# A change to a kernel

A Trainium2 kernel in Tile. Each change is traced through the code before it is run; then its result is given, and at the end why.

## The inputs

From the reference program:

~~~python
D_MODEL = 1024
BATCH = 1
SEQ = 512
DEPTH = 1
CHUNK = 64
CONV_WIDTH = 31
CONV_DIM = D_MODEL
RWKV_DIM = D_MODEL
RWKV_HEAD = 64
RWKV_HEADS = RWKV_DIM // RWKV_HEAD
DECAY_LORA = 64
AAA_LORA = 64
GATE_LORA = 128
D_FF = 4 * D_MODEL
N_BRANCH = 2
RMS_EPS = 1e-6
LN_EPS = 1e-5
GN_EPS = 64e-5
RWKV_COLS = 3 * RWKV_DIM + DECAY_LORA + AAA_LORA + GATE_LORA
IN_COLS = 2 * CONV_DIM + RWKV_COLS + N_BRANCH * D_MODEL
kernel_name = 'hybrid_conformer_rwkv7_adaln_block'
_first_inputs = setup_inputs
_narrow_inputs = setup_inputs
~~~

The reference program's inputs, by name, type and shape:

~~~text
x: float32 [1, 512, 1024]
c: float32 [1, 1024]
w_ada: float32 [1, 1024, 6144]
b_ada: float32 [1, 6144]
g_norm1: float32 [1, 1024]
w_in: float32 [1, 1024, 7424]
conv_w: float32 [1, 31, 1024]
conv_b: float32 [1, 1024]
conv_ln_g: float32 [1, 1024]
conv_ln_b: float32 [1, 1024]
w_conv_pw: float32 [1, 1024, 1024]
b_conv_pw: float32 [1, 1024]
rwkv_mix: float32 [1, 3328]
rwkv_w0: float32 [1, 1024]
rwkv_w2: float32 [1, 64, 1024]
rwkv_a0: float32 [1, 1024]
rwkv_a2: float32 [1, 64, 1024]
rwkv_g2: float32 [1, 128, 1024]
rwkv_k_k: float32 [1, 1024]
rwkv_k_a: float32 [1, 1024]
rwkv_r_k: float32 [1, 16, 64]
rwkv_gn_g: float32 [1, 1024]
rwkv_gn_b: float32 [1, 1024]
w_rwkv_o: float32 [1, 1024, 1024]
w_out: float32 [1, 1024, 1024]
g_norm2: float32 [1, 1024]
w_ff1: float32 [1, 1024, 4096]
w_ff2: float32 [1, 4096, 1024]
g_final: float32 [1024]
~~~

## The kernel

This version passes the check below.

~~~python
from contextlib import ExitStack
import concourse.bass as bass
import concourse.tile as tile
from concourse import mybir
from concourse._compat import with_exitstack
F32 = mybir.dt.float32
F32R = mybir.dt.float32r
AF = mybir.ActivationFunctionType
ALU = mybir.AluOpType
AX = mybir.AxisListType
PSUM = bass.MemoryType.PSUM
P = 128
T = 512
D = 1024
KC = 8
C = 64
NCH = 8
TAPS = 31
PAD = TAPS - 1
KAPPA = 0.6065306597126334
VEC = {}
_n = 0
for _name, _w in (
    ("c", 8), ("b_ada", 48), ("g_norm1", 8), ("conv_b", 8), ("ln_g", 8), ("ln_b", 8), ("b_pw", 8),
    ("mix", 26), ("w0", 8), ("a0", 8), ("k_k", 8), ("k_a", 8), ("r_k", 8), ("gn_g", 8), ("gn_b", 8),
    ("g_norm2", 8), ("g_final", 8), ("conv_w", 8 * TAPS),
):
    VEC[_name] = (_n, _w)
    _n += _w
NVEC = _n
CST = {}
_n = 0
for _name, _w in (("ident", 128), ("gmask", 128), ("blk", 128), ("ones", 128), ("blk32", 32), ("e32", 128),
                  ("cmask", 512), ("sel4", 1)):
    CST[_name] = (_n, _w)
    _n += _w
NCST = _n
@with_exitstack
def tile_block(ctx: ExitStack, tc: tile.TileContext, xT, vec, cst, x0, w_ada, w_in, w2a2, g2w,
               w_pw, w_o, w_out, w_ff1, w_ff2, out, dbg=None):
    nc = tc.nc
    sb = ctx.enter_context(tc.tile_pool(name="sb", bufs=1))
    pools = {}
    ps = ctx.enter_context(tc.tile_pool(name="ps", bufs=1, space=PSUM))
    dve, act, pool, pe = nc.vector, nc.scalar, nc.gpsimd, nc.tensor
    cnt = [0]
    def nm(s):
        cnt[0] += 1
        return f"{s}{cnt[0]}"
    def t2k(shape=(P, T), dt=F32, tag="t2k", bufs=9):
        return sb.tile(list(shape), dt, name=nm(tag), tag=tag, bufs=bufs)
    def b8(dt=F32, shape=(P, 4, T)):
        return sb.tile(list(shape), dt, name=nm("b8"), tag="b8", bufs=8)
    def g8(dt=F32, shape=(P, 4, T)):
        return pools["B"].tile(list(shape), dt, name=nm("g8"), tag="g8", bufs=8)
    def psum(tag, bufs, shape=(P, T)):
        return ps.tile(list(shape), F32, name=nm(tag), tag=tag, bufs=bufs)
    def pmisc(shape=(P, T)):
        return psum("misc", 2, shape)
    vt = sb.tile([P, NVEC], F32, name="vt")
    nc.sync.dma_start(vt, vec)
    ct = sb.tile([P, NCST], F32, name="ct")
    nc.scalar.dma_start(ct, cst)
    def V(name, j=0, w=1):
        o = VEC[name][0] + j
        return vt[:, o:o + w]
    def K(name):
        o, w = CST[name]
        return ct[:, o:o + w]
    ident, gmask, blk, ones, blk32, e32, sel4 = (K(n) for n in ("ident", "gmask", "blk", "ones", "blk32", "e32", "sel4"))
    cols = sb.tile([P, 136], F32, name="cols")
    ada = cols[:, 0:48]
    mix1 = cols[:, 48:74]
    ka1 = cols[:, 74:82]
    G1 = cols[:, 82:90]
    G2 = cols[:, 90:98]
    eps = cols[:, 98:101]
    csil = cols[:, 104:112]
    for i, e in enumerate((1e-6, 1e-5, 64e-5)):
        pool.memset(eps[:, i:i + 1], e)
    act.activation(csil, V("c", 0, 8), AF.Silu)
    cs32 = sb.tile([P, KC, 32], F32, name="cs32")
    dve.tensor_copy(cs32, csil.unsqueeze(2).to_broadcast([P, KC, 32]))
    dve.tensor_scalar(mix1, V("mix", 0, 26), -1.0, 1.0, ALU.mult, ALU.add)
    dve.tensor_scalar(ka1, V("k_a", 0, 8), -1.0, 1.0, ALU.mult, ALU.add)
    def ada_part(m, half, src):
        pa = pmisc()
        for j in range(4):
            for kc in range(KC):
                q = kc % 4
                pe.matmul(pa[32 * q:32 * q + 32, j * P:(j + 1) * P], cs32[:, kc, :], src(kc, j),
                          start=kc < 4, stop=kc >= 4, tile_position=(0, 32 * q))
        row = t2k()
        act.copy(row, pa)
        pc = pmisc((P, 4))
        for j in range(4):
            pe.matmul(pc[:, j:j + 1], row[:, j * P:(j + 1) * P], sel4, start=True, stop=True)
        o = m * 8 + half * 4
        dve.tensor_tensor(ada[:, o:o + 4], pc, V("b_ada", o, 4), ALU.add)
    xt = []
    for i in range(2):
        xb = b8()
        nc.sync.dma_start(xb, xT[i * 512:(i + 1) * 512].rearrange("(k p) t -> p k t", p=P))
        xt.append(xb)
    for m in (1, 0):
        for half in range(2):
            ch = []
            for i in range(2):
                wa = b8(shape=(P, KC, 256))
                c0 = m * D + half * 512 + i * 256
                eng = nc.sync if i == 0 else nc.scalar
                eng.dma_start(wa, w_ada[:, c0:c0 + 256].rearrange("(k p) c -> p k c", p=P))
                ch.append(wa)
            ada_part(m, half, lambda kc, j: ch[j // 2][:, kc, (j % 2) * P:(j % 2) * P + P])
    dve.scalar_tensor_tensor(G1, ada[:, 8:16], 1.0, V("g_norm1", 0, 8), ALU.add, ALU.mult)
    def rms(src):
        pss = psum("ch", 2)
        for kc in range(KC):
            sq = t2k()
            act.activation(sq, src(kc), AF.Square)
            pe.matmul(pss, ones, sq, start=kc == 0, stop=kc == KC - 1)
        rt = t2k()
        act.activation(rt, pss, AF.Sqrt, scale=1.0 / D, bias=eps[:, 0:1])
        rs = t2k()
        dve.reciprocal(rs, rt)
        return rs
    def pair(al=None):
        t = [(al or b8)(F32R) for _ in range(2)]
        return lambda kc: t[kc // 4][:, kc % 4, :]
    def modulate(src, G, shift):
        rs = rms(src)
        H, L = pair(), pair()
        for kc in range(KC):
            t = t2k()
            dve.scalar_tensor_tensor(t, src(kc), G[:, kc:kc + 1], rs, ALU.mult, ALU.mult)
            act.activation(H(kc), t, AF.Identity, bias=shift[:, kc:kc + 1])
            dve.scalar_tensor_tensor(L(kc), t, shift[:, kc:kc + 1], H(kc), ALU.add, ALU.subtract)
        return H, L
    hH, hL = modulate(lambda kc: xt[kc // 4][:, kc % 4, :], G1, ada[:, 0:8])
    def dense(src, r0, c0, aH, aL, eng=None):
        raw = sb.tile([P, KC, P], F32, name=nm("raw"), tag="raw", bufs=3)
        nc.sync.dma_start(raw, src[r0:r0 + D, c0:c0 + P].rearrange("(k p) c -> p k c", p=P))
        wH = sb.tile([P, KC, P], F32R, name=nm("wH"), tag="wH", bufs=2)
        wL = sb.tile([P, KC, P], F32R, name=nm("wL"), tag="wL", bufs=2)
        act.copy(wH, raw)
        (eng or pool).tensor_tensor(wL, raw, wH, ALU.subtract)
        acc = psum("mm", 2)
        for kc in range(KC):
            pe.matmul(acc, wH[:, kc, :], aH(kc), start=kc == 0, stop=False)
            pe.matmul(acc, wH[:, kc, :], aL(kc), start=False, stop=False)
            pe.matmul(acc, wL[:, kc, :], aH(kc), start=False, stop=kc == KC - 1)
        return acc
    def w_in_block(c0):
        return dense(w_in, 0, c0, hH, hL)
    def shifted(acc, dst, j):
        act.activation(dst, acc, AF.Copy, scale=mix1[:, j:j + 1])
        dve.scalar_tensor_tensor(dst[:, 1:T], acc[:, 0:T - 1], V("mix", j), dst[:, 1:T], ALU.mult, ALU.add)
    R0 = 2 * D
    xwa = sb.tile([P, T], F32, name="xwa")
    sgx = sb.tile([P, T], F32, name="sgx")
    shifted(w_in_block(R0 + 3 * D), xwa, 24)
    act.activation(xwa[0:64, :], xwa[0:64, :], AF.Tanh)
    shifted(w_in_block(R0 + 3 * D + P), sgx, 25)
    act.activation(sgx, sgx, AF.Sigmoid)
    conv_out = [b8(), b8()]
    def conv_in(p):
        acc_b = w_in_block(D + p * P)
        sz = t2k()
        act.activation(sz, acc_b, AF.Sigmoid)
        z = sb.tile([P, PAD + T], F32, name=nm("z"), tag="z", bufs=3)
        pool.memset(z[:, 0:PAD], 0.0)
        acc_a = w_in_block(p * P)
        dve.tensor_tensor(z[:, PAD:], acc_a, sz, ALU.mult)
        return z
    def conv_taps(p, z):
        acc = psum("conv", 1)
        w = lambda j: V("conv_w", p * TAPS + j)
        act.activation(acc, z[:, 0:T], AF.Identity, scale=w(0), bias=V("conv_b", p))
        for j in range(1, TAPS):
            o = acc if j < TAPS - 1 else conv_out[p // 4][:, p % 4, :]
            dve.scalar_tensor_tensor(o, z[:, j:j + T], w(j), acc, ALU.mult, ALU.add)
    yo = [b8(), b8()]
    NB = 2
    def r3(ap):
        return ap.rearrange("p (c t) -> p c t", t=C)
    def atile(tag, shape, bufs=1):
        return pools["A"].tile(list(shape), F32, name=nm(tag), tag=tag, bufs=bufs)
    class Grp:
        pass
    def group_prep(g):
        G = Grp()
        G.AR = atile("AR", (P, NB, NCH, 2 * C))
        G.UV = atile("UV", (P, NB, NCH, 2, C))
        G.bkT = atile("bkT", (P, NB, NCH, 2, C))
        G.G = atile("G", (P, NB, 2, NCH, P))
        G.PC = atile("PC", (P, NB, NCH), 2)
        ks = []
        pss = pmisc()
        for b in range(NB):
            p = g * NB + b
            k = t2k()
            shifted(w_in_block(R0 + D + p * P), k, 8 + p)
            ks.append(k)
            sq = t2k()
            act.activation(sq, k, AF.Square, scale=V("k_k", p))
            pe.matmul(pss[32 * b:32 * b + 32, :], blk32, sq, start=True, stop=True, tile_position=(0, 32 * b))
        rn = t2k()
        act.activation(rn[0:64, :], pss[0:64, :], AF.Sqrt)
        dve.tensor_scalar(rn[0:64, :], rn[0:64, :], 1e-12, None, ALU.max)
        dve.reciprocal(rn[0:64, :], rn[0:64, :])
        for b in range(NB):
            p = g * NB + b
            k = ks[b]
            w2t = sb.tile([P, P], F32, name=nm("w2t"), tag="w2t", bufs=2)
            nc.sync.dma_start(w2t, w2a2[:, p * P:(p + 1) * P])
            pw = pmisc()
            pe.matmul(pw, w2t[0:64, :], xwa[0:64, :], start=True, stop=True)
            sg = t2k()
            act.activation(sg, pw, AF.Sigmoid, bias=V("w0", p))
            pa = pmisc()
            pe.matmul(pa, w2t[64:128, :], xwa[64:128, :], start=True, stop=True)
            a = t2k()
            act.activation(a, pa, AF.Sigmoid, bias=V("a0", p))
            cum = t2k()
            dve.tensor_tensor_scan(cum, K("cmask"), sg, 0.0, ALU.mult, ALU.add)
            Pt = atile("Pt", (P, NCH, C + 1), 2)
            pool.memset(Pt[:, :, 0:1], 1.0)
            act.activation(Pt[:, :, 1:], r3(cum), AF.Exp, scale=-KAPPA)
            pool.tensor_copy(G.PC[:, b, :], Pt[:, :, C])
            Pi = t2k()
            act.activation(Pi, cum, AF.Exp, scale=KAPPA)
            prn = pmisc()
            pe.matmul(prn, e32[32 * b:32 * b + 32, :], rn[32 * b:32 * b + 32, :], start=True, stop=True)
            kkn = t2k()
            dve.scalar_tensor_tensor(kkn, k, V("k_k", p), prn, ALU.mult, ALU.mult)
            dve.scalar_tensor_tensor(G.AR[:, b, :, 0:C], r3(kkn), -1.0, Pt[:, :, 0:C], ALU.mult, ALU.mult)
            BK = atile("BK", (P, NCH, 3 * C), 2)
            pool.tensor_tensor(kkn, kkn, a, ALU.mult)
            dve.tensor_tensor(BK[:, :, C:2 * C], r3(kkn), r3(Pi), ALU.mult)
            act.activation(a, a, AF.Identity, scale=V("k_a", p), bias=ka1[:, p:p + 1])
            kp = t2k()
            pool.tensor_tensor(kp, k, a, ALU.mult)
            dve.tensor_tensor(BK[:, :, 0:C], r3(kp), r3(Pi), ALU.mult)
            act.copy(BK[64:128, :, 2 * C:3 * C], BK[64:128, :, 0:C])
            for cq in range(2):
                pt = pmisc((P, 4, 2, C))
                for i in range(4):
                    pe.transpose(pt[:, i].rearrange("p e t -> p (e t)"), BK[:, cq * 4 + i, 0:2 * C], ident)
                cs = slice(cq * 4, cq * 4 + 4)
                act.copy(G.bkT[:, b, cs, 0, :], pt[:, :, 0, :])
                act.copy(G.bkT[0:64, b, cs, 1, :], pt[64:128, :, 1, :])
                act.copy(G.bkT[64:128, b, cs, 1, :], pt[0:64, :, 1, :])
            r = t2k()
            shifted(w_in_block(R0 + p * P), r, p)
            dve.tensor_tensor(G.AR[:, b, :, C:2 * C], r3(r), Pt[:, :, 1:], ALU.mult)
            for e in range(2):
                for cq in range(2):
                    pg = pmisc((P, 4, P))
                    for i in range(4):
                        c = cq * 4 + i
                        pe.matmul(pg[:, i, :], BK[64 * e:64 * e + 64, c, C * e:C * e + 2 * C],
                                  G.AR[64 * e:64 * e + 64, b, c, :], start=True, stop=True)
                    dve.tensor_tensor(G.G[:, b, e, cq * 4:cq * 4 + 4, :], pg,
                                      gmask.unsqueeze(1).to_broadcast([P, 4, P]), ALU.mult)
            dve.scalar_tensor_tensor(r, r, V("r_k", p), kp, ALU.mult, ALU.mult)
            pb = pmisc()
            pe.matmul(pb, blk, r, start=True, stop=True)
            v = t2k()
            shifted(w_in_block(R0 + 2 * D + p * P), v, 16 + p)
            dve.tensor_tensor(yo[p // 4][:, p % 4, :], pb, v, ALU.mult)
            pv = pmisc((P, 4, 2, C))
            for i in range(4):
                pe.transpose(pv[:, i].rearrange("p e t -> p (e t)"), v[:, i * P:(i + 1) * P], ident)
            for par in range(2):
                for e in range(2):
                    act.copy(G.UV[64 * e:64 * e + 64, b, par::2, e, :], pv[64 * par:64 * par + 64, :, e, :])
        return G
    def group_solve(G):
        U = NB * NCH
        AD = atile("s4", (P, 2, NB, NCH, 32), 2)
        for q in range(4):
            d, e = q % 2, 1 - q // 2
            for h in range(2):
                act.copy(AD[32 * q:32 * q + 32, h], G.G[32 * q:32 * q + 32, :, e, :, 32 * d:32 * d + 32])
        AT = atile("s4", (P, 32, 32), 2)
        dve.transpose(AT, AD.rearrange("p h b c t -> p t (h b c)"))
        X = atile("X", (P, 32, 16))
        nc.sync.dma_start(X, x0.rearrange("p (t c) -> p t c", c=16))
        tmp = atile("tm", (P, 144))
        for s in range(31):
            n, w = 31 - s, s // 2 + 1
            tv = tmp[:, 0:n * w].rearrange("p (t c) -> p t c", c=w)
            dve.tensor_tensor(tv, AT[:, s + 1:32, s].unsqueeze(2).to_broadcast([P, n, w]),
                              X[:, s, 0:w].unsqueeze(1).to_broadcast([P, n, w]), ALU.mult)
            dve.tensor_tensor(X[:, s + 1:32, 0:w], X[:, s + 1:32, 0:w], tv, ALU.add)
        Xf = atile("s4", (P, 32, 16, 2), 2)
        act.copy(Xf[:, :, :, 0], X)
        dve.stream_shuffle(Xf[:, :, :, 1], X, [(i + 16) % 32 for i in range(32)])
        Xv = Xf.rearrange("p t c h -> p t (c h)")
        T1 = atile("s4", (P, 32, 32), 2)
        dve.transpose(T1.rearrange("p u c -> p c u"), Xv.rearrange("p t c -> p c t"))
        TT = atile("TT", (P, 32, 32))
        G.solved = dve.transpose(TT.rearrange("p u t -> p t u"), Xv)
        for q in range(4):
            d, e = q % 2, 1 - q // 2
            act.copy(G.G[32 * q:32 * q + 32, :, e, :, 32 * d:32 * d + 32],
                     TT[32 * q:32 * q + 32, 0:U, :].rearrange("p (b c) t -> p b c t", b=NB))
        W = atile("s4", (P, U, 32), 2)
        pw = pmisc((P, U, 32))
        px = pmisc((P, NB, NCH, 32))
        for lo in (0, 64):
            e = 1 - lo // 64
            for u in range(U):
                pe.matmul(pw[lo + 32:lo + 64, u, :], G.G[lo:lo + 32, u // NCH, e, u % NCH, 32:64], T1[lo:lo + 32, u, :],
                          start=True, stop=True, tile_position=(lo, lo + 32))
            act.copy(W[lo + 32:lo + 64], pw[lo + 32:lo + 64])
            for u in range(U):
                pe.matmul(px[lo:lo + 32, u // NCH, u % NCH, :], W[lo + 32:lo + 64, u, :], TT[lo + 32:lo + 64, u, :],
                          start=True, stop=True, tile_position=(lo + 32, lo))
            act.copy(G.G[lo:lo + 32, :, e, :, 32:64], px[lo:lo + 32])
    def group_chain(G):
        Y = atile("Yt", (P, NCH, NB, C))
        S = None
        heads = [(b, e) for b in range(NB) for e in range(2)]
        for c in range(NCH):
            pf = psum("ch", 2, (P, NB, C))
            for b, e in heads:
                lo, ot = 64 * e, 64 * (1 - e)
                if S is not None:
                    pe.matmul(pf[ot:ot + 64, b, :], G.AR[lo:lo + 64, b, c, 0:C], S[lo:lo + 64, b, :],
                              start=True, stop=False)
                pe.matmul(pf[ot:ot + 64, b, :], G.G[lo:lo + 64, b, e, c, 0:C], G.UV[lo:lo + 64, b, c, e, :],
                          start=S is None, stop=True)
            Fs = atile("F", (P, NB, C), 2)
            act.copy(Fs, pf)
            pu = psum("ch", 2, (P, NB, C))
            for b, e in heads:
                ot = 64 * (1 - e)
                pe.matmul(pu[ot:ot + 64, b, :], G.G[ot:ot + 64, b, e, c, 0:C], Fs[ot:ot + 64, b, :],
                          start=True, stop=True)
            act.copy(G.UV[64:128, :, c, 0, :], pu[64:128])
            dve.tensor_copy(G.UV[0:64, :, c, 1, :], pu[0:64])
            if c < NCH - 1:
                pn = psum("ch", 2, (P, NB, C))
                for b, e in heads:
                    lo = 64 * e
                    pe.matmul(pn[lo:lo + 64, b, :], G.bkT[:, b, c, e, :], G.UV[:, b, c, e, :], start=True, stop=True)
                Sn = atile("S", (P, NB, C), 2)
                pcb = G.PC[:, :, c].unsqueeze(2).to_broadcast([P, NB, C])
                if S is None:
                    dve.tensor_tensor(Sn, pn, pcb, ALU.mult)
                else:
                    sp = atile("sp", (P, NB, C))
                    dve.tensor_tensor(sp, pn, S, ALU.add)
                    dve.tensor_tensor(Sn, sp, pcb, ALU.mult)
            if c % 2 == 0:
                py = psum("Y", 1, (P, 2, NB, C))
            for b, e in heads:
                lo = 64 * e
                o = py[lo:lo + 64, c % 2, b, :]
                if S is not None:
                    pe.matmul(o, G.AR[lo:lo + 64, b, c, C:2 * C], S[lo:lo + 64, b, :], start=True, stop=False)
                pe.matmul(o, G.G[:, b, e, c, C:2 * C], G.UV[:, b, c, e, :], start=S is None, stop=True)
            if c % 2 == 1:
                act.copy(Y[:, c - 1:c + 1], py)
            if c < NCH - 1:
                S = Sn
        return Y
    def group_post(g, Y):
        N = NCH * NB
        Yv = Y.rearrange("p c b i -> p (c b) i")
        st = atile("st", (P, 4, N))
        dve.reduce_sum(st[:, 0, :], Yv, AX.X)
        dve.tensor_scalar(st[:, 0, :], st[:, 0, :], 1.0 / C, None, ALU.mult)
        dve.tensor_tensor(Yv, Yv, st[:, 0, :].unsqueeze(2).to_broadcast([P, N, C]), ALU.subtract)
        sq = atile("s4", (P, N, C), 2)
        act.activation(sq, Yv, AF.Square)
        dve.reduce_sum(st[:, 1, :], sq, AX.X)
        act.activation(st[:, 2, :], st[:, 1, :], AF.Sqrt, scale=1.0 / C, bias=eps[:, 2:3])
        dve.reciprocal(st[:, 3, :], st[:, 2, :])
        dve.tensor_tensor(Yv, Yv, st[:, 3, :].unsqueeze(2).to_broadcast([P, N, C]), ALU.mult)
        for b in range(NB):
            p = g * NB + b
            o = yo[p // 4][:, p % 4, :]
            pt = pmisc()
            for c in range(NCH):
                for lo in (0, 64):
                    pe.matmul(pt[lo:lo + 64, c * C:(c + 1) * C], Y[lo:lo + 64, c, b, :], ident[lo:lo + 64, lo:lo + 64],
                              start=True, stop=True)
            dve.scalar_tensor_tensor(o, pt, V("gn_g", p), o, ALU.mult, ALU.add)
            g2t = sb.tile([P, P], F32, name=nm("g2t"), tag="g2t", bufs=2)
            nc.sync.dma_start(g2t, g2w[:, p * P:(p + 1) * P])
            pg = pmisc()
            pe.matmul(pg, g2t, sgx, start=True, stop=True)
            dve.scalar_tensor_tensor(o, o, V("gn_b", p), pg, ALU.add, ALU.mult)
    def ada_late(m, half):
        ch = []
        for j in range(4):
            wa = sb.tile([P, KC, P], F32, name=nm("raw"), tag="raw", bufs=3)
            c0 = m * D + half * 512 + j * P
            nc.sync.dma_start(wa, w_ada[:, c0:c0 + P].rearrange("(k p) c -> p k c", p=P))
            ch.append(wa)
        ada_part(m, half, lambda kc, j: ch[j][:, kc, :])
    stA = ExitStack()
    pools["A"] = stA.enter_context(tc.tile_pool(name="rwkv", bufs=1))
    late = [(m, h) for m in (4, 3, 2, 5) for h in range(2)]
    GT0 = R0 + 3 * D + 2 * P
    dram = ctx.enter_context(tc.tile_pool(name="dram", bufs=1, space=bass.MemoryType.DRAM))
    gate_d = [dram.tile([P, T], F32, name=f"gate{j}", tag=f"gate{j}") for j in range(16)]
    def gate_in(j):
        t = t2k()
        act.activation(t, w_in_block(GT0 + j * P), AF.Sigmoid)
        nc.sync.dma_start(gate_d[j], t)
    def gate_out(j):
        t = t2k()
        nc.sync.dma_start(t, gate_d[j])
        return t
    INS = lambda i: getattr(i, "inst", getattr(i, "ins", i))
    conv_sched = [[1, 2], [3, 4], [5, 6], [7]]
    gate_sched = [range(0, 3), range(3, 6), range(6, 10), range(10, 16)]
    zs = {0: conv_in(0)}
    prev = None
    for g in range(4):
        G = group_prep(g)
        if prev is not None:
            group_post(g - 1, prev)
        group_solve(G)
        prev = group_chain(G)
        for p in ([0] if g == 0 else []) + conv_sched[g]:
            if p:
                zs[p] = conv_in(p)
            with tc.issue_after(INS(G.solved)):
                conv_taps(p, zs[p])
        for j in gate_sched[g]:
            gate_in(j)
        for i in range(2):
            ada_late(*late[g * 2 + i])
    group_post(3, prev)
    stA.close()
    pools["B"] = ctx.enter_context(tc.tile_pool(name="late", bufs=1))
    co = lambda j: conv_out[j // 4][:, j % 4, :]
    pm = psum("ch", 2)
    for j in range(KC):
        pe.matmul(pm, ones, co(j), start=j == 0, stop=j == KC - 1)
    mean = t2k()
    act.activation(mean, pm, AF.Copy, scale=1.0 / D)
    pvv = psum("ch", 2)
    for j in range(KC):
        dve.tensor_tensor(co(j), co(j), mean, ALU.subtract)
        sq = t2k()
        act.activation(sq, co(j), AF.Square)
        pe.matmul(pvv, ones, sq, start=j == 0, stop=j == KC - 1)
    rt = t2k()
    act.activation(rt, pvv, AF.Sqrt, scale=1.0 / D, bias=eps[:, 1:2])
    lrs = t2k()
    dve.reciprocal(lrs, rt)
    cH, cL = pair(), pair()
    for j in range(KC):
        dve.tensor_tensor(co(j), co(j), lrs, ALU.mult)
        act.activation(co(j), co(j), AF.Silu, scale=V("ln_g", j), bias=V("ln_b", j))
        act.copy(cH(j), co(j))
        pool.tensor_tensor(cL(j), co(j), cH(j), ALU.subtract)
    yH, yL = pair(g8), pair(g8)
    for j in range(KC):
        o = yo[j // 4][:, j % 4, :]
        act.copy(yH(j), o)
        dve.tensor_tensor(yL(j), o, yH(j), ALU.subtract)
    grt = [g8(), g8()]
    gr = lambda j: grt[j // 4][:, j % 4, :]
    for j in range(KC):
        acc = dense(w_o, 0, j * P, yH, yL)
        gt = gate_out(8 + j)
        dve.tensor_tensor(gr(j), acc, gt, ALU.mult)
    mH, mL = pair(), pair()
    for j in range(KC):
        acc = dense(w_pw, 0, j * P, cH, cL)
        gt = gate_out(j)
        dve.scalar_tensor_tensor(gt, acc, V("b_pw", j), gt, ALU.add, ALU.mult)
        dve.tensor_tensor(gt, gt, gr(j), ALU.add)
        act.copy(mH(j), gt)
        dve.tensor_tensor(mL(j), gt, mH(j), ALU.subtract)
    x1t = [g8(), g8()]
    x1 = lambda j: x1t[j // 4][:, j % 4, :]
    for i in range(2):
        nc.scalar.dma_start(x1t[i], xT[i * 512:(i + 1) * 512].rearrange("(k p) t -> p k t", p=P))
    for j in range(KC):
        acc = dense(w_out, 0, j * P, mH, mL)
        dve.scalar_tensor_tensor(x1(j), acc, ada[:, 16 + j:17 + j], x1(j), ALU.mult, ALU.add)
    dve.scalar_tensor_tensor(G2, ada[:, 32:40], 1.0, V("g_norm2", 0, 8), ALU.add, ALU.mult)
    h2H, h2L = modulate(x1, G2, ada[:, 24:32])
    for g in range(4):
        al = g8 if g % 2 == 0 else b8
        rH, rL = pair(al), pair(al)
        for f in range(8):
            acc = dense(w_ff1, 0, (g * 8 + f) * P, h2H, h2L)
            t = t2k()
            act.activation(t, acc, AF.Relu)
            dve.tensor_tensor(t, t, t, ALU.mult)
            act.copy(rH(f), t)
            dve.tensor_tensor(rL(f), t, rH(f), ALU.subtract)
        for j in range(KC):
            acc = dense(w_ff2, g * D, j * P, rH, rL)
            dve.scalar_tensor_tensor(x1(j), acc, ada[:, 40 + j:41 + j], x1(j), ALU.mult, ALU.add)
    rs = rms(x1)
    for j in range(KC):
        y = t2k()
        dve.scalar_tensor_tensor(y, x1(j), V("g_final", j), rs, ALU.mult, ALU.mult)
        nc.sync.dma_start(out[j * P:(j + 1) * P, :], y)
_INS = ["xT", "vec", "cst", "x0", "w_ada", "w_in", "w2a2", "g2w", "w_pw", "w_o", "w_out", "w_ff1", "w_ff2"]
def _consts():
    import numpy as np
    c = np.zeros((P, NCST), np.float32)
    def put(name, a):
        o, w = CST[name]
        c[:, o:o + w] = a
    i = np.arange(P)
    put("ident", np.eye(P, dtype=np.float32))
    s, t = (i % 64)[:, None], (i % 64)[None, :]
    put("gmask", np.where((i < 64)[None, :], t > s, t >= s))
    put("blk", (i // 64)[:, None] == (i // 64)[None, :])
    put("ones", 1.0)
    put("blk32", (i // 64)[:, None] == (np.arange(32) // 16)[None, :])
    put("e32", (i % 32)[:, None] == (16 * (i // 64))[None, :])
    put("cmask", (np.arange(512) % 64 != 0)[None, :])
    put("sel4", (i % 32 == 0)[:, None])
    tt, cc = np.arange(32)[None, :, None], np.arange(16)[None, None, :]
    return c, (tt == 2 * cc + (i % 32 // 16)[:, None, None]).reshape(P, 512).astype(np.float32)
def _layout(inputs):
    import numpy as np
    def col(a):
        return np.asarray(a).reshape(-1, P).T
    I = {k: np.asarray(v) for k, v in inputs.items()}
    parts = {
        "c": col(I["c"]), "b_ada": col(I["b_ada"]), "g_norm1": col(I["g_norm1"]), "conv_b": col(I["conv_b"]),
        "ln_g": col(I["conv_ln_g"]), "ln_b": col(I["conv_ln_b"]), "b_pw": col(I["b_conv_pw"]),
        "mix": col(I["rwkv_mix"]), "w0": col(I["rwkv_w0"]), "a0": col(I["rwkv_a0"]), "k_k": col(I["rwkv_k_k"]),
        "k_a": col(I["rwkv_k_a"]), "r_k": col(I["rwkv_r_k"]), "gn_g": col(I["rwkv_gn_g"]), "gn_b": col(I["rwkv_gn_b"]),
        "g_norm2": col(I["g_norm2"]), "g_final": col(I["g_final"]),
        "conv_w": I["conv_w"].reshape(TAPS, 8, P).transpose(2, 1, 0).reshape(P, 8 * TAPS),
    }
    return {
        "xT": I["x"][0].T, "vec": np.concatenate([parts[n] for n in VEC], axis=1), "cst": _consts()[0], "x0": _consts()[1],
        "w_ada": I["w_ada"][0], "w_in": I["w_in"][0],
        "w2a2": np.concatenate([I["rwkv_w2"][0], I["rwkv_a2"][0]], axis=0), "g2w": I["rwkv_g2"][0],
        "w_pw": I["w_conv_pw"][0], "w_o": I["w_rwkv_o"][0], "w_out": I["w_out"][0],
        "w_ff1": I["w_ff1"][0], "w_ff2": I["w_ff2"][0],
    }
def kernel(**inputs):
    import numpy as np
    import concourse.bacc as bacc
    from concourse.bass_utils import run_bass_kernel_spmd
    nc = bacc.Bacc("TRN2", target_bir_lowering=False, num_devices=1)
    laid = _layout(inputs)
    arrays, args = {}, []
    for name in _INS:
        a = np.ascontiguousarray(laid[name])
        arrays[f"in_{name}_dram"] = a
        args.append(nc.dram_tensor(f"in_{name}_dram", a.shape, mybir.dt.from_np(a.dtype), kind="ExternalInput").ap())
    args.append(nc.dram_tensor("out_0_dram", (D, T), F32, kind="ExternalOutput").ap())
    with tile.TileContext(nc) as tc:
        tile_block(tc, *args)
    r = run_bass_kernel_spmd(nc, [arrays], core_ids=[0])
    return np.ascontiguousarray(r.results[0]["out_0_dram"].T)[None]
~~~

## The check

Each version is built for the chip and then run in the instruction-level simulator with its race detector on. The run must end, and the outputs must be finite and agree with the reference within bounds. A version can fail by a data race, a semaphore race, a deadlock, NaN or inf, wrong values, a read of memory that it has not written, or a refusal by the build. The simulator fills memory that was never written with NaN and refuses most reads of bytes that still belong to an earlier tile. Tile gives a tile its slot at its first write; tiles of one tag take their slots in the order in which the code first writes them, while other ready work may be reordered; a deadlock over slots is found when the kernel is built.

## Change 1, to the kernel above

~~~diff
--- before.py
+++ after.py
@@ -30,8 +30,8 @@
 NVEC = _n
 CST = {}
 _n = 0
-for _name, _w in (("ident", 128), ("gmask", 128), ("blk", 128), ("ones", 128), ("blk32", 32), ("e32", 128),
-                  ("cmask", 512), ("sel4", 1)):
+for _name, _w in (("ident", 128), ("gmask", 128), ("blk", 128), ("ones", 128), ("blk32", 32), ("e4", 512),
+                  ("cmask", 512)):
     CST[_name] = (_n, _w)
     _n += _w
 NCST = _n
@@ -47,10 +47,10 @@
     def nm(s):
         cnt[0] += 1
         return f"{s}{cnt[0]}"
-    def t2k(shape=(P, T), dt=F32, tag="t2k", bufs=9):
+    def t2k(shape=(P, T), dt=F32, tag="t2k", bufs=15):
         return sb.tile(list(shape), dt, name=nm(tag), tag=tag, bufs=bufs)
     def b8(dt=F32, shape=(P, 4, T)):
-        return sb.tile(list(shape), dt, name=nm("b8"), tag="b8", bufs=8)
+        return sb.tile(list(shape), dt, name=nm("b8"), tag="b8", bufs=6)
     def g8(dt=F32, shape=(P, 4, T)):
         return pools["B"].tile(list(shape), dt, name=nm("g8"), tag="g8", bufs=8)
     def psum(tag, bufs, shape=(P, T)):
@@ -60,14 +60,14 @@
     vt = sb.tile([P, NVEC], F32, name="vt")
     nc.sync.dma_start(vt, vec)
     ct = sb.tile([P, NCST], F32, name="ct")
-    nc.scalar.dma_start(ct, cst)
     def V(name, j=0, w=1):
         o = VEC[name][0] + j
         return vt[:, o:o + w]
     def K(name):
         o, w = CST[name]
         return ct[:, o:o + w]
-    ident, gmask, blk, ones, blk32, e32, sel4 = (K(n) for n in ("ident", "gmask", "blk", "ones", "blk32", "e32", "sel4"))
+    ident, gmask, blk, ones, blk32 = (K(n) for n in ("ident", "gmask", "blk", "ones", "blk32"))
+    e4 = K("e4").rearrange("p (q c) -> p q c", c=P)
     cols = sb.tile([P, 136], F32, name="cols")
     ada = cols[:, 0:48]
     mix1 = cols[:, 48:74]
@@ -78,65 +78,79 @@
     csil = cols[:, 104:112]
     for i, e in enumerate((1e-6, 1e-5, 64e-5)):
         pool.memset(eps[:, i:i + 1], e)
-    act.activation(csil, V("c", 0, 8), AF.Silu)
-    cs32 = sb.tile([P, KC, 32], F32, name="cs32")
-    dve.tensor_copy(cs32, csil.unsqueeze(2).to_broadcast([P, KC, 32]))
     dve.tensor_scalar(mix1, V("mix", 0, 26), -1.0, 1.0, ALU.mult, ALU.add)
     dve.tensor_scalar(ka1, V("k_a", 0, 8), -1.0, 1.0, ALU.mult, ALU.add)
-    def ada_part(m, half, src):
-        pa = pmisc()
-        for j in range(4):
-            for kc in range(KC):
-                q = kc % 4
-                pe.matmul(pa[32 * q:32 * q + 32, j * P:(j + 1) * P], cs32[:, kc, :], src(kc, j),
-                          start=kc < 4, stop=kc >= 4, tile_position=(0, 32 * q))
-        row = t2k()
-        act.copy(row, pa)
+    act.activation(csil, V("c", 0, 8), AF.Silu)
+    def ada_part(m, half, pieces, alloc):
+        c0 = m * D + half * 512
+        acc = t2k()
+        kc = 0
+        for n in pieces:
+            wa = alloc(n)
+            nc.sync.dma_start(wa, w_ada[kc * P:(kc + n) * P, c0:c0 + 512].rearrange("(k p) c -> p k c", p=P))
+            for i in range(n):
+                if kc == 0:
+                    dve.tensor_scalar(acc, wa[:, i, :], csil[:, 0:1], None, ALU.mult)
+                else:
+                    dve.scalar_tensor_tensor(acc, wa[:, i, :], csil[:, kc:kc + 1], acc, ALU.mult, ALU.add)
+                kc += 1
         pc = pmisc((P, 4))
         for j in range(4):
-            pe.matmul(pc[:, j:j + 1], row[:, j * P:(j + 1) * P], sel4, start=True, stop=True)
+            pe.matmul(pc[:, j:j + 1], acc[:, j * P:(j + 1) * P], ones[:, 0:1], start=True, stop=True)
         o = m * 8 + half * 4
         dve.tensor_tensor(ada[:, o:o + 4], pc, V("b_ada", o, 4), ALU.add)
+    def rms_sum(src, ssum, kc, eng):
+        if kc == 0:
+            act.activation(ssum, src, AF.Square)
+        else:
+            sq = t2k()
+            act.activation(sq, src, AF.Square)
+            eng.tensor_tensor(ssum, ssum, sq, ALU.add)
+    def bcast_rows(dst, rows):
+        for q in range(4):
+            pe.matmul(dst[:, q * P:(q + 1) * P], e4[:, q, :], rows, start=True, stop=True)
+    def rms_finish(ssum, ei):
+        pq = pmisc((P, P))
+        for q in range(4):
+            pe.matmul(pq[32 * q:32 * q + 32, :], ones[:, 0:32], ssum[:, q * P:(q + 1) * P], start=True, stop=True,
+                      tile_position=(0, 32 * q))
+        rt = t2k((P, P))
+        act.activation(rt, pq, AF.Sqrt, scale=1.0 / D, bias=eps[:, ei:ei + 1])
+        rs = t2k((P, P))
+        dve.reciprocal(rs, rt)
+        pr = pmisc()
+        bcast_rows(pr, rs)
+        return pr
+    def pair(al=None):
+        t = [(al or b8)(F32R) for _ in range(2)]
+        return lambda kc: t[kc // 4][:, kc % 4, :]
     xt = []
     for i in range(2):
         xb = b8()
         nc.sync.dma_start(xb, xT[i * 512:(i + 1) * 512].rearrange("(k p) t -> p k t", p=P))
         xt.append(xb)
-    for m in (1, 0):
-        for half in range(2):
-            ch = []
-            for i in range(2):
-                wa = b8(shape=(P, KC, 256))
-                c0 = m * D + half * 512 + i * 256
-                eng = nc.sync if i == 0 else nc.scalar
-                eng.dma_start(wa, w_ada[:, c0:c0 + 256].rearrange("(k p) c -> p k c", p=P))
-                ch.append(wa)
-            ada_part(m, half, lambda kc, j: ch[j // 2][:, kc, (j % 2) * P:(j % 2) * P + P])
+    x0f = lambda kc: xt[kc // 4][:, kc % 4, :]
+    nc.sync.dma_start(ct, cst)
+    ssum = t2k()
+    for kc in range(KC):
+        rms_sum(x0f(kc), ssum, kc, pool)
+    pr = rms_finish(ssum, 0)
+    rs = t2k()
+    act.copy(rs, pr)
+    for kc in range(KC):
+        pool.tensor_tensor(x0f(kc), x0f(kc), rs, ALU.mult)
+    b8n = lambda n: b8(shape=(P, n, 512))
+    ada_part(1, 0, (4, 4), b8n)
+    ada_part(1, 1, (4, 4), b8n)
     dve.scalar_tensor_tensor(G1, ada[:, 8:16], 1.0, V("g_norm1", 0, 8), ALU.add, ALU.mult)
-    def rms(src):
-        pss = psum("ch", 2)
-        for kc in range(KC):
-            sq = t2k()
-            act.activation(sq, src(kc), AF.Square)
-            pe.matmul(pss, ones, sq, start=kc == 0, stop=kc == KC - 1)
-        rt = t2k()
-        act.activation(rt, pss, AF.Sqrt, scale=1.0 / D, bias=eps[:, 0:1])
-        rs = t2k()
-        dve.reciprocal(rs, rt)
-        return rs
-    def pair(al=None):
-        t = [(al or b8)(F32R) for _ in range(2)]
-        return lambda kc: t[kc // 4][:, kc % 4, :]
-    def modulate(src, G, shift):
-        rs = rms(src)
-        H, L = pair(), pair()
-        for kc in range(KC):
-            t = t2k()
-            dve.scalar_tensor_tensor(t, src(kc), G[:, kc:kc + 1], rs, ALU.mult, ALU.mult)
-            act.activation(H(kc), t, AF.Identity, bias=shift[:, kc:kc + 1])
-            dve.scalar_tensor_tensor(L(kc), t, shift[:, kc:kc + 1], H(kc), ALU.add, ALU.subtract)
-        return H, L
-    hH, hL = modulate(lambda kc: xt[kc // 4][:, kc % 4, :], G1, ada[:, 0:8])
+    ada_part(0, 0, (4, 4), b8n)
+    ada_part(0, 1, (4, 2, 2), b8n)
+    hH, hL = pair(), pair()
+    for kc in range(KC):
+        t = t2k()
+        dve.tensor_scalar(t, x0f(kc), G1[:, kc:kc + 1], ada[:, kc:kc + 1], ALU.mult, ALU.add)
+        act.copy(hH(kc), t)
+        (dve if kc % 3 else pool).tensor_tensor(hL(kc), t, hH(kc), ALU.subtract)
     def dense(src, r0, c0, aH, aL, eng=None):
         raw = sb.tile([P, KC, P], F32, name=nm("raw"), tag="raw", bufs=3)
         nc.sync.dma_start(raw, src[r0:r0 + D, c0:c0 + P].rearrange("(k p) c -> p k c", p=P))
@@ -162,7 +176,9 @@
     act.activation(xwa[0:64, :], xwa[0:64, :], AF.Tanh)
     shifted(w_in_block(R0 + 3 * D + P), sgx, 25)
     act.activation(sgx, sgx, AF.Sigmoid)
-    conv_out = [b8(), b8()]
+    csum = sb.tile([P, T], F32, name="csum")
+    dram = ctx.enter_context(tc.tile_pool(name="dram", bufs=1, space=bass.MemoryType.DRAM))
+    conv_d = dram.tile([D, T], F32, name="conv_d")
     def conv_in(p):
         acc_b = w_in_block(D + p * P)
         sz = t2k()
@@ -176,9 +192,12 @@
         acc = psum("conv", 1)
         w = lambda j: V("conv_w", p * TAPS + j)
         act.activation(acc, z[:, 0:T], AF.Identity, scale=w(0), bias=V("conv_b", p))
+        o = csum if p == 0 else t2k()
         for j in range(1, TAPS):
-            o = acc if j < TAPS - 1 else conv_out[p // 4][:, p % 4, :]
-            dve.scalar_tensor_tensor(o, z[:, j:j + T], w(j), acc, ALU.mult, ALU.add)
+            dve.scalar_tensor_tensor(acc if j < TAPS - 1 else o, z[:, j:j + T], w(j), acc, ALU.mult, ALU.add)
+        nc.sync.dma_start(conv_d[p * P:(p + 1) * P, :], o)
+        if p:
+            pool.tensor_tensor(csum, csum, o, ALU.add)
     yo = [b8(), b8()]
     NB = 2
     def r3(ap):
@@ -195,7 +214,7 @@
         G.G = atile("G", (P, NB, 2, NCH, P))
         G.PC = atile("PC", (P, NB, NCH), 2)
         ks = []
-        pss = pmisc()
+        pss = pmisc((P, NB, P))
         for b in range(NB):
             p = g * NB + b
             k = t2k()
@@ -203,11 +222,13 @@
             ks.append(k)
             sq = t2k()
             act.activation(sq, k, AF.Square, scale=V("k_k", p))
-            pe.matmul(pss[32 * b:32 * b + 32, :], blk32, sq, start=True, stop=True, tile_position=(0, 32 * b))
-        rn = t2k()
-        act.activation(rn[0:64, :], pss[0:64, :], AF.Sqrt)
-        dve.tensor_scalar(rn[0:64, :], rn[0:64, :], 1e-12, None, ALU.max)
-        dve.reciprocal(rn[0:64, :], rn[0:64, :])
+            for q in range(4):
+                pe.matmul(pss[32 * q:32 * q + 32, b, :], blk32, sq[:, q * P:(q + 1) * P], start=True, stop=True,
+                          tile_position=(0, 32 * q))
+        rn = t2k((P, NB, P))
+        act.activation(rn, pss, AF.Sqrt)
+        dve.tensor_scalar(rn, rn, 1e-12, None, ALU.max)
+        dve.reciprocal(rn, rn)
         for b in range(NB):
             p = g * NB + b
             k = ks[b]
@@ -230,7 +251,7 @@
             Pi = t2k()
             act.activation(Pi, cum, AF.Exp, scale=KAPPA)
             prn = pmisc()
-            pe.matmul(prn, e32[32 * b:32 * b + 32, :], rn[32 * b:32 * b + 32, :], start=True, stop=True)
+            bcast_rows(prn, rn[:, b, :])
             kkn = t2k()
             dve.scalar_tensor_tensor(kkn, k, V("k_k", p), prn, ALU.mult, ALU.mult)
             dve.scalar_tensor_tensor(G.AR[:, b, :, 0:C], r3(kkn), -1.0, Pt[:, :, 0:C], ALU.mult, ALU.mult)
@@ -393,19 +414,9 @@
             pg = pmisc()
             pe.matmul(pg, g2t, sgx, start=True, stop=True)
             dve.scalar_tensor_tensor(o, o, V("gn_b", p), pg, ALU.add, ALU.mult)
-    def ada_late(m, half):
-        ch = []
-        for j in range(4):
-            wa = sb.tile([P, KC, P], F32, name=nm("raw"), tag="raw", bufs=3)
-            c0 = m * D + half * 512 + j * P
-            nc.sync.dma_start(wa, w_ada[:, c0:c0 + P].rearrange("(k p) c -> p k c", p=P))
-            ch.append(wa)
-        ada_part(m, half, lambda kc, j: ch[j][:, kc, :])
     stA = ExitStack()
     pools["A"] = stA.enter_context(tc.tile_pool(name="rwkv", bufs=1))
-    late = [(m, h) for m in (4, 3, 2, 5) for h in range(2)]
     GT0 = R0 + 3 * D + 2 * P
-    dram = ctx.enter_context(tc.tile_pool(name="dram", bufs=1, space=bass.MemoryType.DRAM))
     gate_d = [dram.tile([P, T], F32, name=f"gate{j}", tag=f"gate{j}") for j in range(16)]
     def gate_in(j):
         t = t2k()
@@ -433,34 +444,33 @@
                 conv_taps(p, zs[p])
         for j in gate_sched[g]:
             gate_in(j)
-        for i in range(2):
-            ada_late(*late[g * 2 + i])
     group_post(3, prev)
     stA.close()
     pools["B"] = ctx.enter_context(tc.tile_pool(name="late", bufs=1))
-    co = lambda j: conv_out[j // 4][:, j % 4, :]
+    cot = [b8(), b8()]
+    co = lambda j: cot[j // 4][:, j % 4, :]
+    for i in range(2):
+        nc.sync.dma_start(cot[i], conv_d[i * 512:(i + 1) * 512].rearrange("(k p) t -> p k t", p=P))
     pm = psum("ch", 2)
-    for j in range(KC):
-        pe.matmul(pm, ones, co(j), start=j == 0, stop=j == KC - 1)
+    pe.matmul(pm, ones, csum, start=True, stop=True)
     mean = t2k()
     act.activation(mean, pm, AF.Copy, scale=1.0 / D)
-    pvv = psum("ch", 2)
+    vsum = t2k()
     for j in range(KC):
         dve.tensor_tensor(co(j), co(j), mean, ALU.subtract)
-        sq = t2k()
-        act.activation(sq, co(j), AF.Square)
-        pe.matmul(pvv, ones, sq, start=j == 0, stop=j == KC - 1)
-    rt = t2k()
-    act.activation(rt, pvv, AF.Sqrt, scale=1.0 / D, bias=eps[:, 1:2])
-    lrs = t2k()
-    dve.reciprocal(lrs, rt)
-    cH, cL = pair(), pair()
-    for j in range(KC):
-        dve.tensor_tensor(co(j), co(j), lrs, ALU.mult)
+        rms_sum(co(j), vsum, j, pool)
+    plr = rms_finish(vsum, 1)
+    cH, cL = pair(g8), pair(g8)
+    for j in range(KC):
+        dve.tensor_tensor(co(j), co(j), plr, ALU.mult)
         act.activation(co(j), co(j), AF.Silu, scale=V("ln_g", j), bias=V("ln_b", j))
         act.copy(cH(j), co(j))
-        pool.tensor_tensor(cL(j), co(j), cH(j), ALU.subtract)
-    yH, yL = pair(g8), pair(g8)
+        dve.tensor_tensor(cL(j), co(j), cH(j), ALU.subtract)
+    adan = lambda n: pools["B"].tile([P, n, 512], F32, name=nm("adaw"), tag="adaw", bufs=2)
+    for m in (2, 4, 3):
+        for half in range(2):
+            ada_part(m, half, (2, 2, 2, 2), adan)
+    yH, yL = pair(b8), pair(g8)
     for j in range(KC):
         o = yo[j // 4][:, j % 4, :]
         act.copy(yH(j), o)
@@ -483,11 +493,22 @@
     x1 = lambda j: x1t[j // 4][:, j % 4, :]
     for i in range(2):
         nc.scalar.dma_start(x1t[i], xT[i * 512:(i + 1) * 512].rearrange("(k p) t -> p k t", p=P))
+    ssum = t2k()
     for j in range(KC):
         acc = dense(w_out, 0, j * P, mH, mL)
         dve.scalar_tensor_tensor(x1(j), acc, ada[:, 16 + j:17 + j], x1(j), ALU.mult, ALU.add)
+        rms_sum(x1(j), ssum, j, dve)
     dve.scalar_tensor_tensor(G2, ada[:, 32:40], 1.0, V("g_norm2", 0, 8), ALU.add, ALU.mult)
-    h2H, h2L = modulate(x1, G2, ada[:, 24:32])
+    pr = rms_finish(ssum, 0)
+    h2H, h2L = pair(), pair()
+    for kc in range(KC):
+        t = t2k()
+        dve.scalar_tensor_tensor(t, x1(kc), G2[:, kc:kc + 1], pr, ALU.mult, ALU.mult)
+        act.activation(h2H(kc), t, AF.Identity, bias=ada[:, 24 + kc:25 + kc])
+        dve.scalar_tensor_tensor(h2L(kc), t, ada[:, 24 + kc:25 + kc], h2H(kc), ALU.add, ALU.subtract)
+    for half in range(2):
+        ada_part(5, half, (2, 2, 2, 2), adan)
+    ssum = t2k()
     for g in range(4):
         al = g8 if g % 2 == 0 else b8
         rH, rL = pair(al), pair(al)
@@ -501,10 +522,12 @@
         for j in range(KC):
             acc = dense(w_ff2, g * D, j * P, rH, rL)
             dve.scalar_tensor_tensor(x1(j), acc, ada[:, 40 + j:41 + j], x1(j), ALU.mult, ALU.add)
-    rs = rms(x1)
+            if g == 3:
+                rms_sum(x1(j), ssum, j, dve)
+    pr = rms_finish(ssum, 0)
     for j in range(KC):
         y = t2k()
-        dve.scalar_tensor_tensor(y, x1(j), V("g_final", j), rs, ALU.mult, ALU.mult)
+        dve.scalar_tensor_tensor(y, x1(j), V("g_final", j), pr, ALU.mult, ALU.mult)
         nc.sync.dma_start(out[j * P:(j + 1) * P, :], y)
 _INS = ["xT", "vec", "cst", "x0", "w_ada", "w_in", "w2a2", "g2w", "w_pw", "w_o", "w_out", "w_ff1", "w_ff2"]
 def _consts():
@@ -520,9 +543,9 @@
     put("blk", (i // 64)[:, None] == (i // 64)[None, :])
     put("ones", 1.0)
     put("blk32", (i // 64)[:, None] == (np.arange(32) // 16)[None, :])
-    put("e32", (i % 32)[:, None] == (16 * (i // 64))[None, :])
+    q = np.arange(4)
+    put("e4", (i[:, None, None] == 32 * q[None, :, None] + 16 * (i // 64)[None, None, :]).reshape(P, 512))
     put("cmask", (np.arange(512) % 64 != 0)[None, :])
-    put("sel4", (i % 32 == 0)[:, None])
     tt, cc = np.arange(32)[None, :, None], np.arange(16)[None, None, :]
     return c, (tt == 2 * cc + (i % 32 // 16)[:, None, None]).reshape(P, 512).astype(np.float32)
 def _layout(inputs):
~~~

### Trace

1. The hunks, in order.
 - Constants: `e32` and `sel4` go, `e4` (512 columns) comes.
 - `t2k` goes from 9 to 15 buffers, tag `b8` from 8 to 6.
 - The `ct` load moves to the sync queue. `e4` becomes a `p q c` view.
 - `cs32` goes. `ada_part` now accumulates on VectorE and sums over partitions with a one-column matmul.
 - `rms_sum`, `bcast_rows`, `rms_finish` are new. `x0f` is normalised in place before the modulation.
 - `hH`, `hL` come from `t`. `csum` and DRAM tile `conv_d` replace `conv_out`.
 - `group_prep`: `pss` is now `(P, NB, P)` and `rn` fills all partitions.
 - `ada_late` goes. Later `ada_part` calls use tag `adaw` in pool B.
 - Tail: `cot` in `b8`, `cH`/`cL` in `g8`, `yH` in `b8`, `yL` in `g8`, `h2H`/`h2L` written out with `pair()`, the norms through `rms_finish`.
 - Host: `put("e4", ...)`.

2. Constants. Does `e4` select the right row? Row i is set where i = 32q + 16*(column // 64). With `blk32`, row 32q + 0..15 holds head 0 for time block q and 32q + 16..31 holds head 1. So `bcast_rows` puts head 0 on outputs 0..63 and head 1 on 64..127. With `ones[:, 0:32]` all 32 rows of a quadrant are equal, so the same selection serves the norms. The width is 4*128 = 512, matching CST. The values are right.

3. SBUF space, in bytes per partition.
 - Pool `sb`: `vt` 442*4 = 1768, `ct` 1568*4 = 6272, `cols` 544, `t2k` 15*2048 = 30720, `b8` 6*8192 = 49152, `raw` 12288, `wH` and `wL` 16384, `xwa`/`sgx`/`csum` 6144, `z` 3*2168 = 6504, `w2t` and `g2t` 2048. The sum is 131824.
 - Pool A: AR, UV, bkT 24576, G 16384, PC 128, Pt 4160, BK 12288, s4 8192, X 2048, tm 576, TT 4096, Yt 4096, F 1024, S 1024, sp 512, st 256. The sum is 79360.
 - Total 211184, against about 208 KiB = 212992 usable as the Trainium skill's SBUF page gives it. The earlier code sums to 212724, so the new total is smaller.
 - Pool B: `g8` 65536 plus `adaw` 2*4096 = 73728, below pool A. Space closes.

4. PSUM. Tags misc 2, ch 2, mm 2, conv 1, Y 1 make 8 banks, unchanged. `pq` is `(P, P)`; its four matmuls write quadrants 32q..32q+31 with `tile_position=(0, 32 * q)`, one row tile. Each clears bits in its own quadrant only. In `pss`, b = 0 and b = 1 share a quadrant and use disjoint columns with `start=True, stop=True`, so no partial sum is open. In `bcast_rows` four single matmuls write disjoint columns, complete each time. In `rms_finish`, `pq` and `pr` use the two misc slots, and `pq` dies at the Sqrt. Closed.

5. Operands. Does GpSimd touch PSUM? `eng` is `pool` with `ssum` and `sq` in SBUF, and the `x0f` multiply uses `rs`, copied by `act.copy(rs, pr)`. `pool.tensor_tensor(csum, csum, o, ALU.add)` is SBUF only. VectorE with `plr`, `pr` or `prn` takes one PSUM tensor each. Closed.

6. Early values. `ssum` is first written by the kc == 0 Square. `t = x0f*G1 + ada` is the former modulation with `rs` applied earlier. `ada_part` multiplies rows kc*128+p by `csil[:, kc]`, sums eight, then sums partitions with a ones column: equal to c @ w_ada. Pieces (4,4) and (4,2,2) both reach 8. Columns `m = 2, 4, 3` are written before `w_out` and the second norm, and 5 before the feed-forward. Closed.

7. Convolution spill. `o` is `csum` for p = 0, stored to `conv_d` rows 0..127, and the p = 1 add comes after that read in code, so Tile orders it. All eight row blocks are written before the `cot` loads. `csum` then holds the sum of eight. Closed.

8. Tag `b8` with 6 slots, start: `xt` 2. Each (4,4) `ada_part` takes 2 and frees them. `hH`, `hL` take 4, with `xt` making 6. `yo` 2 takes the `xt` slots after `hL`. The inputs `hH`/`hL` are last read by `gate_in(15)`, so `cot` can follow.

9. Tail. `yo` 2, `cot` 2, `yH` 2 make 6. `mH`, `mL` need 4 beside `yH` 2: `yo` and `cot` are finished once `yH`, `yL`, `cH`, `cL` are written, none of which waits on `mH`. Fits. `g8` holds `cH`, `cL` 4, `yL` 2, `grt` 2, which makes 8; `x1t` follows freed ones. Fits.

10. Does the feed-forward fit? `h2H, h2L = pair(), pair()` uses the default `b8`: 4 tiles. They are read in `acc = dense(w_ff1, 0, (g * 8 + f) * P, h2H, h2L)` for every g, last at g = 3, f = 7. The line `al = g8 if g % 2 == 0 else b8` is unchanged.
 - g = 0: `rH`, `rL` 4 in `g8` plus `x1t` 2 make 6 of 8. Fits.
 - g = 1: `rH`, `rL` are 4 more tiles of `b8`. Demand is 4 + 4 = 8 against 6 slots. `mH`, `mL` and `yH` can all be gone, leaving exactly 2 free.
 - f = 0: `act.copy(rH(0), t)` takes slot five, and the first write of `rL(0)` takes slot six. f = 1..3 stay in those tiles.
 - f = 4: `act.copy(rH(4), t)` is the first write of the second `rH` tile and finds no slot.

11. Could a slot come free? The first `rH` and `rL` tiles are released only after `dense(w_ff2, 1024, j * P, rH, rL)` has run for all j, and each such group reads `rH(4)`..`rH(7)`, which are not written. `h2H` and `h2L` are released only after the w_ff1 blocks of g = 3. Those lie behind: the `raw`, `wH`, `wL` and `mm` tiles of `dense` take their slots in code order, and the `w_ff2` blocks of g = 1, which come first, cannot finish without `rH(4)`..`rH(7)`. Writes wait for a release, and the release waits for those writes. With 8 slots the same count was exactly 8, so the reduction to 6 removes what this loop used. No reordering of other work changes it.

12. Remaining: `t2k` at 15 exceeds 9, with live additions of `ssum`, `rn`, `o` and `acc`; no shortage shows. The final `ssum` is first written at g == 3, j == 0, before `rms_finish`.

13. Weighing: arithmetic, PSUM and space close. The one fault is the slot count of `b8` in the g = 1 feed-forward pass, certain on every schedule and met while the kernel is built. The forecast is a deadlock over slots.

Verdict before the run: it deadlocks (chance of passing: 3 in 100).

### Result

The version deadlocked.

~~~text
DeadlockException: Deadlock detected!
Tile b81108_6990 (needed by I-7171, InstTensorCopy from kernel.py::520) is waiting for a slot of tag 'b8' of pool 'sb' (bufs=6); all of that tag's slots are held by b81006_6358, b81007_6359, b81008_6360, b81009_6361, b81107_6989, b81109_6991.
Tile wH1160_7347 (needed by I-7349, InstTensorCopy from kernel.py::159) is waiting for a slot of tag 'wH' of pool 'sb' (bufs=2); all of that tag's slots are held by wH1152_7283, wH1156_7315.
Tile raw1171_7441 (needed by I-7442, InstDMACopy from kernel.py::156) is waiting for a slot of tag 'raw' of pool 'sb' (bufs=3); all of that tag's slots are held by raw1159_7345, raw1163_7377, raw1167_7409.
If the tiles on a line above must be live at the same time, raise bufs= for their tag or give some of them another tag.
  line 583, in kernel: with tile.TileContext(nc) as tc:
~~~

## Trying a fix

Step 10 found it: `b81108_6990` is the second `rH` tile of g = 1; `b81006_6358` to `b81009_6361` are `h2H` and `h2L`, and `b81107_6989` and `b81109_6991` the first `rH` and `rL`. Moving odd `rL` to `g8` leaves `b8` exactly six.

~~~diff
--- before.py
+++ after.py
@@ -512,5 +512,5 @@
     for g in range(4):
         al = g8 if g % 2 == 0 else b8
-        rH, rL = pair(al), pair(al)
+        rH, rL = pair(al), pair(g8)
         for f in range(8):
             acc = dense(w_ff1, 0, (g * 8 + f) * P, h2H, h2L)
~~~

For odd g, `b8` holds four `h2H`/`h2L` tiles and two `rH` tiles: 6 of 6. `g8` holds two `x1t` tiles, four from the even pass and two odd `rL` tiles: 8 of 8. Later passes reuse tiles whose `w_ff2` reads come earlier in code. No buffer is added, so space is unchanged. Both tags are full, and a hidden race or wrong value remains possible, but no cyclic wait remains in the count. Chance of passing: 88 in 100.

The patched version passed the check.

The pass confirms that the slot cycle is gone and that no second fault reached the check; the patched version was not run on a chip. The patch cures the fault for the check. It gives up no overlap by the count: the odd pass can still take its four tiles while the even pass's four are live. What it spends is the last two free `g8` slots. The printed code shows no other place that needs mending.

## Why change 1 failed

The rule that decides is the one stated in the check: a tile takes a slot of its tag at its first write, so a loop whose tiles must be live together needs that many slots. Before the change, `bufs=8` on `b8` exactly covered the two `h2` pairs and the two odd feed-forward pairs. The loop's allocation of `rH` and `rL` did not change; the cut to 6 took away the two slots that protected it.

On a chip. The build stops while the instructions are being ordered, so no program exists and nothing reaches a chip.

The trace in hindsight. The forecast was right, and for the cause that the run reported. Steps 10 and 11 decided it: the first counts the tiles of `b8` and names the write that finds no slot, and the second shows why none comes free.

Two asides do not bear on the forecast. Step 12 lists `rn` among the additions to `t2k`, although the earlier kernel already took `rn` from that tag. Step 6 writes `c @ w_ada` where `csil` holds the Silu of `c`.

The space totals recount to 131824, 79360 and 211184 bytes, and the earlier total to 212724. The pass of the patched version shows no slot or value fault left as far as the check sees, which also covers the open remark of step 12 on `t2k` at 15 slots.

To carry over. When a change lowers the `bufs` of a shared tag, recount the tiles of that tag that are live together at every use, including unchanged loops such as an alternating allocator beside long-lived inputs.
